# A change to a kernel

A Trainium2 kernel in Tile for eight cores. Each change is traced through the code before it is run; then its result is given, and at the end why.

## The reference

~~~python
import jax, jax.numpy as jnp
from jax import lax
import numpy as np
D_MODEL = 1024
BATCH = 1
SEQ = 1024
DEPTH = 1
HEAD_DIM = 64
RET_HEADS = 8
DSA_HEADS = 8
RET_WIDTH = RET_HEADS * HEAD_DIM
DSA_WIDTH = DSA_HEADS * HEAD_DIM
MIX_WIDTH = RET_WIDTH + DSA_WIDTH
IDX_HEADS = 8
IDX_DIM = 64
TOPK_MAX = 256
RET_CHUNK = 128
Q_BLOCK = 128
D_FF = 2816
CONV_WIDTH = 3
ROPE_THETA = 10000.0
EPS = 1e-6
IN_SIZES = (RET_WIDTH, RET_WIDTH, RET_WIDTH, RET_WIDTH,
            DSA_WIDTH, HEAD_DIM, HEAD_DIM,
            IDX_HEADS * IDX_DIM, IDX_DIM, IDX_HEADS)
IN_WIDTH = 4 * RET_WIDTH + DSA_WIDTH + 2 * HEAD_DIM + IDX_HEADS * IDX_DIM + IDX_DIM + IDX_HEADS
kernel_name = "hymba_retention_dsa_convglu_sandwich"
def rms_norm(x, g):
    xf = x.astype(jnp.float32)
    y = xf * lax.rsqrt(jnp.mean(xf * xf, axis=-1, keepdims=True) + EPS)
    return (y * g.astype(jnp.float32)).astype(x.dtype)
def rope_tables(seq_len, dim):
    inv = ROPE_THETA ** (-jnp.arange(0, dim, 2, dtype=jnp.float32) / dim)
    ang = jnp.arange(seq_len, dtype=jnp.float32)[:, None] * inv[None, :]
    return jnp.cos(ang), jnp.sin(ang)
def apply_rope(x, cos, sin):
    shape = (cos.shape[0],) + (1,) * (x.ndim - 3) + (cos.shape[1],)
    c = cos.reshape(shape)
    s = sin.reshape(shape)
    xf = x.astype(jnp.float32)
    x1, x2 = jnp.split(xf, 2, axis=-1)
    return jnp.concatenate([x1 * c - x2 * s, x2 * c + x1 * s], axis=-1).astype(x.dtype)
def split_columns(p):
    pts, acc = [], 0
    for n in IN_SIZES[:-1]:
        acc += n
        pts.append(acc)
    return jnp.split(p, pts, axis=-1)
def retention(q, k, v, gate):
    B, S, H, d = q.shape
    C = RET_CHUNK
    N = S // C
    f32 = jnp.float32
    log_g = jnp.log(1.0 - 2.0 ** (-5.0 - jnp.arange(H, dtype=f32)))
    qf = q.astype(f32).reshape(B, N, C, H, d)
    kf = (k.astype(f32) * d ** -0.5).reshape(B, N, C, H, d)
    vf = v.astype(f32).reshape(B, N, C, H, d)
    pos = jnp.arange(C, dtype=f32)
    diff = pos[:, None] - pos[None, :]
    decay_in = jnp.where(diff >= 0, jnp.exp(log_g[:, None, None] * jnp.maximum(diff, 0.0)), 0.0)
    scores = jnp.einsum('bnchd,bnmhd->bnhcm', qf, kf) * decay_in[None, None]
    inner = jnp.einsum('bnhcm,bnmhd->bnchd', scores, vf)
    zeta = jnp.exp(log_g[:, None] * (C - 1.0 - pos)[None, :])
    chunk_state = jnp.einsum('bnmhk,hm,bnmhv->bnhkv', kf, zeta, vf)
    chunk_decay = jnp.exp(log_g * C)[None, :, None, None]
    def step(R, s):
        return chunk_decay * R + s, R
    _, prev = lax.scan(step, jnp.zeros((B, H, d, d), f32), jnp.moveaxis(chunk_state, 1, 0))
    prev = jnp.moveaxis(prev, 0, 1)
    xi = jnp.exp(log_g[:, None] * (pos + 1.0)[None, :])
    cross = jnp.einsum('bnchk,bnhkv,hc->bnchv', qf, prev, xi)
    o = (inner + cross).reshape(B, S, H, d)
    o = o * lax.rsqrt(jnp.mean(o * o, axis=-1, keepdims=True) + EPS)
    o = o * jax.nn.silu(gate.astype(f32).reshape(B, S, H, d))
    return o.reshape(B, S, H * d).astype(q.dtype)
def dsa_attention(q, k, v, qi, ki, wi):
    B, S, H, d = q.shape
    k_sel = min(TOPK_MAX, S // 4)
    NB = S // Q_BLOCK
    wi = wi * (IDX_HEADS ** -0.5 * IDX_DIM ** -0.5)
    def to_blocks(a):
        return jnp.moveaxis(a.reshape((B, NB, Q_BLOCK) + a.shape[2:]), 1, 0)
    key_pos = jnp.arange(S, dtype=jnp.int32)
    def block_fn(args):
        qb, qib, wib, blk = args
        t = blk * Q_BLOCK + jnp.arange(Q_BLOCK, dtype=jnp.int32)
        rel = jax.nn.relu(jnp.einsum('bthe,bse->bths', qib, ki))
        iscore = jnp.einsum('bths,bth->bts', rel, wib).astype(jnp.float32)
        causal = key_pos[None, :] <= t[:, None]
        iscore = jnp.where(causal[None], iscore, -jnp.inf)
        _, sel = lax.top_k(iscore, k_sel)
        valid = sel <= t[None, :, None]
        k_g = jax.vmap(lambda kb, ib: kb[ib])(k, sel)
        v_g = jax.vmap(lambda vb, ib: vb[ib])(v, sel)
        logits = jnp.einsum('bthd,btkd->bhtk', qb, k_g).astype(jnp.float32) * d ** -0.5
        logits = jnp.where(valid[:, None], logits, -1e30)
        p = jax.nn.softmax(logits, axis=-1).astype(v.dtype)
        return jnp.einsum('bhtk,btkd->bthd', p, v_g)
    out = lax.map(block_fn, (to_blocks(q), to_blocks(qi), to_blocks(wi),
                             jnp.arange(NB, dtype=jnp.int32)))
    return jnp.moveaxis(out, 0, 1).reshape(B, S, H * d)
def causal_dwconv(h, w, b):
    S = h.shape[1]
    hp = jnp.pad(h, ((0, 0), (CONV_WIDTH - 1, 0), (0, 0)))
    y = b
    for j in range(CONV_WIDTH):
        y = y + hp[:, j:j + S] * w[j]
    return y
def setup_float32(seed: int = 0) -> dict:
    key = jax.random.key(0)
    ks = jax.random.split(key, 11)
    f32 = jnp.float32
    nrm = lambda k, shape, scale: jax.random.normal(k, shape, f32) * scale
    gain = lambda k: 1.0 + 0.02 * jax.random.normal(k, (DEPTH, D_MODEL), f32)
    return {
        "x": jax.random.normal(ks[0], (BATCH, SEQ, D_MODEL), f32),
        "mix_norm_pre": gain(ks[1]),
        "mix_norm_post": gain(ks[2]),
        "w_in": nrm(ks[3], (DEPTH, D_MODEL, IN_WIDTH), D_MODEL ** -0.5),
        "w_out": nrm(ks[4], (DEPTH, MIX_WIDTH, D_MODEL), MIX_WIDTH ** -0.5),
        "ffn_norm_pre": gain(ks[5]),
        "ffn_norm_post": gain(ks[6]),
        "w_up": nrm(ks[7], (DEPTH, D_MODEL, 2 * D_FF), D_MODEL ** -0.5),
        "conv_w": nrm(ks[8], (DEPTH, CONV_WIDTH, 2 * D_FF), CONV_WIDTH ** -0.5),
        "conv_b": nrm(ks[9], (DEPTH, 2 * D_FF), 0.01),
        "w_down": nrm(ks[10], (DEPTH, D_FF, D_MODEL), D_FF ** -0.5),
    }
def reference_float32(x, mix_norm_pre, mix_norm_post, w_in, w_out, ffn_norm_pre, ffn_norm_post,
              w_up, conv_w, conv_b, w_down):
    B, S, _ = x.shape
    cos_h, sin_h = rope_tables(S, HEAD_DIM)
    cos_i, sin_i = rope_tables(S, IDX_DIM)
    h = x
    for l in range(DEPTH):
        hn = rms_norm(h, mix_norm_pre[l])
        proj = hn @ w_in[l]
        rq, rk, rv, rg, aq, ak, av, iq, ik, iw = split_columns(proj)
        rq = apply_rope(rq.reshape(B, S, RET_HEADS, HEAD_DIM), cos_h, sin_h)
        rk = apply_rope(rk.reshape(B, S, RET_HEADS, HEAD_DIM), cos_h, sin_h)
        rv = rv.reshape(B, S, RET_HEADS, HEAD_DIM)
        ret_out = retention(rq, rk, rv, rg)
        aq = apply_rope(aq.reshape(B, S, DSA_HEADS, HEAD_DIM), cos_h, sin_h)
        ak = apply_rope(ak, cos_h, sin_h)
        iq = apply_rope(iq.reshape(B, S, IDX_HEADS, IDX_DIM), cos_i, sin_i)
        ik = apply_rope(ik, cos_i, sin_i)
        att_out = dsa_attention(aq, ak, av, iq, ik, iw)
        mixed = jnp.concatenate([ret_out, att_out], axis=-1) @ w_out[l]
        h = h + rms_norm(mixed, mix_norm_post[l])
        hn = rms_norm(h, ffn_norm_pre[l])
        up = causal_dwconv(hn @ w_up[l], conv_w[l], conv_b[l])
        g, u = jnp.split(up, 2, axis=-1)
        ffn = (jax.nn.silu(g) * u) @ w_down[l]
        h = h + rms_norm(ffn, ffn_norm_post[l])
    return h
_drawn_inputs = setup_float32
def setup_float32(seed=0):
    import zlib
    import numpy as np
    out = dict(_drawn_inputs(seed))
    spreads = {}
    factors = {'mix_norm_post': 3.387, 'ffn_norm_pre': 3.242, 'ffn_norm_post': 4.76, 'conv_b': 6.842}
    for name, (base, spread) in spreads.items():
        noise = np.random.default_rng([zlib.crc32(name.encode()), seed]).standard_normal(out[name].shape)
        drawn = base * np.exp(spread * noise) if base else spread * noise
        out[name] = __import__('jax').numpy.asarray(drawn.astype(out[name].dtype))
    for name, factor in factors.items():
        out[name] = (out[name] * factor).astype(out[name].dtype)
    return out
def setup_inputs():
    return {k: jnp.asarray(v).astype(jnp.bfloat16) for k, v in setup_float32(0).items()}
def reference(**inputs):
    out = reference_float32(**{k: v.astype(jnp.float32) for k, v in inputs.items()})
    return jax.tree.map(lambda v: v.astype(jnp.bfloat16), out)
~~~

## The kernel

This version passes the check below. Parts that the changes do not touch are left out, as marked.

~~~python
import contextlib
import numpy as np
import ml_dtypes
import concourse.bass as bass
from concourse import mybir
from concourse.replica_groups import PhysicalAddress, get_dma_mask_from_physical, logical_to_physical_core_id
BF = mybir.dt.bfloat16
F16 = mybir.dt.float16
F32 = mybir.dt.float32
ALU = mybir.AluOpType
ACT = mybir.ActivationFunctionType
PSUM = bass.MemoryType.PSUM
GROUP = [list(range(8))]
ROUNDS = 7
HALF = -512.0
NEG = -1e30
# ... lines 17 to 27 stand in the diff
    inv = np.float32(10000.0) ** (-np.arange(0, 64, 2, dtype=np.float32) / np.float32(64))
    ang = np.arange(1024, dtype=np.float32)[:, None] * inv[None]
    lg = np.log(1.0 - 2.0 ** (-5.0 - np.arange(8, dtype=np.float64)))
    loc = np.arange(128, dtype=np.float64)
    p = np.arange(128)
    rows = np.zeros((1024, C_END), np.float32)
    for n in range(8):
        sl = slice(n * 128, (n + 1) * 128)
        t = 128 * (p // 16) + 16 * n + p % 16
        rows[sl, C_COS:C_COS + 32] = np.cos(ang[t])
        rows[sl, C_SIN:C_SIN + 32] = np.sin(ang[t])
        rows[sl, C_POS] = t
        rows[sl, C_BRK] = 1.0 / np.maximum(t + 1 - 255, 1.0)
        rows[sl, C_BRK + 1] = 1.0 / 256
        rows[sl, C_CAP] = np.where(t < 256, -5.5e4, 3e38)
        rows[sl, C_EI:C_EI + 16] = p[:, None] % 16 == np.arange(16)
        rows[sl, C_GS:C_GS + 8] = p[:, None] // 16 == np.arange(8)
        rows[sl, C_COC:C_COC + 32] = np.cos(ang[sl])
# ... lines 46 to 57 stand in the diff
            c = C_W + (s * ROUNDS + r) * 5
            rows[:, c:c + 3] = sign * w
            rows[:, c + 3] = -sign * w * (0.75 * i if r + 2 < ROUNDS else 0.5)
            if r + 1 == ROUNDS:
                rows[:, c:c + 4] = 2 * w, 0, 0, -2 * w
    return rows
def root_of(arm):
# ... lines 65 to 75 left out
def kernel(tc, ins, outs):
    nc = tc.nc
    out = outs[0]
    PE, V, A, G, S = nc.tensor, nc.vector, nc.scalar, nc.gpsimd, nc.sync
    tab_d = nc.inline_tensor(_tables(), name="rowtab")
    idh_d = nc.inline_tensor(np.eye(128, dtype=np.float16), name="identh")
    idb_d = nc.inline_tensor(np.eye(128).astype(ml_dtypes.bfloat16), name="identb")
    def after(inst, earlier, cls=mybir.DependencyClass.Sync):
# ... lines 84 to 94 left out
    ORD = {mybir.EngineType.PE, mybir.EngineType.Activation, mybir.EngineType.DVE, mybir.EngineType.SP, mybir.EngineType.Pool}
    with contextlib.ExitStack() as es:
        cst = es.enter_context(tc.tile_pool(name="cst", bufs=1))
        wk = es.enter_context(tc.tile_pool(name="wk", bufs=1))
        at_cm = tc.tile_pool(name="at", bufs=1)
        at = at_cm.__enter__()
        ps_cm = tc.tile_pool(name="ps", bufs=1, space=PSUM)
# ... lines 102 to 104 left out
        def big():
            return ps.tile([128, 1024], F32, name="big", tag="big", bufs=2)
        def sm(dt=F32):
            return ps.tile([128, 512] if dt == F32 else [128, 1024], dt, name="sm", tag="sm", bufs=4)
        A.preload_act_table_set("natural_log_exp_and_others")
        xc = at.tile([128, 1024], BF, name="xc")
        S.dma_start(out=xc[:], in_=ins["x"][0])
        xb = wk.tile([128, 1024], BF, name="xb")
# ... lines 113 to 120 left out
        gb = cst.tile([128, 4, 1024], BF, name="gb")
        A.dma_start(out=gb[:, 0], in_=ins["mix_norm_pre"][0:1, :].to_broadcast([128, 1024]))
        idh = cst.tile([128, 128], F16, name="idh")
        A.dma_start(out=idh[:], in_=idh_d[:, :])
        tab = cst.tile([128, C_END], F32, name="tab")
        S.dma_start(out=tab[:], in_=tab_d[bass.ds(pid * 128, 128), :])
        w_in = ins["w_in"][0].rearrange("(k p) c -> p k c", p=128)
        wi = wk.tile([128, 8, 3272], BF, name="wi", tag="wbig")
# ... lines 129 to 135 stand in the diff
        V.memset(eps6[:, 1:2], 1e-19)
        V.memset(eps6[:, 2:3], 0.01)
        fz = at.tile([128, 512], BF, name="fz")
        V.memset(fz[:], 0.0)
        iot = at.tile([128, 1024], F32, name="iot", tag="t4", bufs=3)
        G.iota(iot[:], [[1, 1024]], base=0, channel_multiplier=0, allow_small_or_imprecise_dtypes=True)
        iotp = at.tile([128, 128], F32, name="iotp")
        G.iota(iotp[:], [[1, 128]], base=0, channel_multiplier=-1, allow_small_or_imprecise_dtypes=True)
        def warm(n, lhs, rhs):
            f = sm()
            for _ in range(n):
                PE.matmul(f[:], lhs, rhs, start=True, stop=True)
        def rstd(ss, n, k, name):
            t = wk.tile([128, k], F32, name=name + "a")
            A.activation(t[:], ss, ACT.Ln, scale=1.0 / n, bias=eps6[:, 0:1])
            r = wk.tile([128, k], F32, name=name + "r")
            last = A.activation(r[:], t[:], ACT.Exp, scale=-0.5)
            return r, last
        def t4(src, k0):
            p = sm(F16)
            for k in range(4):
                PE.transpose(p[:, k * 128:(k + 1) * 128], src[:, (k0 + k) * 128:(k0 + k + 1) * 128], idh[:])
            return p[:, 0:512].rearrange("p (k r) -> p k r", k=4)
        warm(11, fz[:, 0:128], fz[:])
        junk = at.tile([128, 1024], BF, name="junk", tag="pr", bufs=2)
        ss0 = at.tile([128, 2], F32, name="ss0")
        A.activation(junk[:], xc[:], ACT.Square, accum_out=ss0[:, 0:1])
        xg = at.tile([128, 1024], F32, name="xg", tag="t4", bufs=3)
        V.tensor_tensor(xg[:], xc[:], gb[:, 0], ALU.mult)
        r0, _ = rstd(ss0[:, 0:1], 1024, 1, "r0")
        xs = at.tile([128, 1024], F16, name="xs", tag="t2b", bufs=2)
        hTc = at.tile([128, 8, 128], F16, name="hTc")
        for c in range(2):
            V.tensor_scalar(xs[:, c * 512:(c + 1) * 512], xg[:, c * 512:(c + 1) * 512], r0[:], None, ALU.mult)
        for c in range(2):
            V.tensor_copy(hTc[:, 4 * c:4 * c + 4, :], t4(xs, 4 * c))
        xg2 = at.tile([128, 1024], F32, name="xg2", tag="t4", bufs=3)
        G.tensor_tensor(xg2[:], xb[:], gb[:, 0], ALU.mult)
        A.activation(junk[:], xb[:], ACT.Square, accum_out=ss0[:, 1:2])
        r02, _ = rstd(ss0[:, 1:2], 1024, 1, "r02")
        xs2 = at.tile([128, 1024], F16, name="xs2", tag="t2b", bufs=2)
        hTs = at.tile([128, 8, 128], F16, name="hTs")
        warm(3, fz[:, 0:128], fz[:])
        def proj(dst, c0, n, h=None):
            h = hTs if h is None else h
            for k in range(8):
                PE.matmul(dst, h[:, k, :], wi[:, k, c0:c0 + n], start=(k == 0), stop=(k == 7))
        tabs = (tab[:, C_COS:C_COS + 32], tab[:, C_SIN:C_SIN + 32])
        tabc = (tab[:, C_COC:C_COC + 32], tab[:, C_SIC:C_SIC + 32])
        def rope_mul(E, src, H, name, tag, bufs, cs):
            t1 = at.tile([128, H, 2, 32], F32, name=name + "t1", tag=tag, bufs=bufs)
            t2 = at.tile([128, H, 2, 32], F32, name=name + "t2", tag=tag, bufs=bufs)
            for t, tb in ((t1, cs[0]), (t2, cs[1])):
                tb = tb.unsqueeze(1).unsqueeze(1) if len(tb.shape) == 2 else tb.unsqueeze(2)
                E.tensor_tensor(t[:], src, tb.to_broadcast([128, H, 2, 32]), ALU.mult)
            return t1[:], t2[:]
        def rope_add(E, dst, t12):
            t1, t2 = t12
            E.tensor_tensor(dst[:, :, 0:32], t1[:, :, 0], t2[:, :, 1], ALU.subtract)
            E.tensor_tensor(dst[:, :, 32:64], t1[:, :, 1], t2[:, :, 0], ALU.add)
        def halves(p):
# ... lines 197 to 204 stand in the diff
        for c in range(2):
            A.activation(xs2[:, c * 512:(c + 1) * 512], xg2[:, c * 512:(c + 1) * 512], ACT.Copy, scale=r02[:])
        ks2 = at.tile([128, 2, 64], F16, name="ks2")
        rope_add(V, ks2, rope_mul(V, halves(pk[:, 0:128]), 2, "kr", "t2k", 3, tabc))
        pay = at.tile([128, 192], F16, name="pay")
        A.copy(pay[:, 128:192], pk[:, 128:192])
        pkt = sm(F16)
        PE.transpose(pkt[:, 0:128], ks2[:].rearrange("p a b -> p (a b)"), idh[:])
        payw = A.copy(pay[:, 0:128], pkt[:, 0:128])
        for c in range(2):
            V.tensor_copy(hTs[:, 4 * c:4 * c + 4, :], t4(xs2, 4 * c))
        ev = at.tile([128, 8, 192], F16, name="ev")
        with tc.collective(replica_groups=GROUP, shared_outs=[ev[:]], sems=1) as cc:
            (recv,) = cc.sems
            inc = cc.remote_dma_broadcast_einops(ev[:], pay[:], remote_sem=recv, repeat="R p f -> S p R f")
            cc.wait_inc(recv, inc, acquire=[ev[:]])
        rtab = []
        for w, col in ((0, C_XI), (1, C_KAP)):
            cs = []
            for a in range(2):
                t = at.tile([128, 8, 32], F32, name=f"rtab{w}{a}")
                G.tensor_tensor(t[:], tabc[a].unsqueeze(1).to_broadcast([128, 8, 32]),
                                tab[:, col:col + 8].unsqueeze(2).to_broadcast([128, 8, 32]), ALU.mult)
                cs.append(t[:])
# ... lines 229 to 235 stand in the diff
        for k in range(0, 8, 2):
            bulk(wo[:, k:k + 2], w_out[:, k:k + 2])
        for i, nm in ((1, "mix_norm_post"), (2, "ffn_norm_pre"), (3, "ffn_norm_post")):
            bulk(gb[:, i], ins[nm][0:1, :].to_broadcast([128, 1024]))
        idb = cst.tile([128, 128], BF, name="idb")
        bulk(idb[:], idb_d[:, :])
        cA = cst.tile([88, 128], BF, name="cA")
        bulk(cA[0:44, :], ins["conv_b"][0].rearrange("(t p) -> t p", p=128))
        bulk(cA[44:88, :], ins["conv_w"][0, 2].rearrange("(t p) -> t p", p=128))
        cB = cst.tile([88, 128], BF, name="cB")
# ... lines 246 to 249 left out
        wus = [None] * NCH
        def load_up(ci, pool, behind=None):
            tgu = pool.tile([128, 2, 8, 256], BF, name=f"wu{ci}", tag=f"wu{ci}")
            for gu in range(2):
                c0 = 2816 * gu + ci * 256
                bulk(tgu[:, gu], w_up[:, :, c0:c0 + 256], behind=behind)
            wus[ci] = tgu
# ... lines 257 to 262 stand in the diff
                PE.transpose(p[:, j * 128:(j + 1) * 128], src[:, 2 * (j0 + j):2 * (j0 + j) + 2].rearrange("p a b -> p (a b)"), idh[:])
            return p[:, 0:256].rearrange("p (j r) -> p j r", j=2)
        def pe_t4(src):
            p = sm(F16)
            for j in range(4):
                PE.transpose(p[:, j * 128:(j + 1) * 128], src[:, 2 * j:2 * j + 2].rearrange("p a b -> p (a b)"), idh[:])
            return p[:, 0:512].rearrange("p (j r) -> p j r", j=4)
        piw = sm()
        proj(piw[:, 0:8], 3264, 8)
        iws = at.tile([128, 8], F32, name="iws")
        V.tensor_copy(iws[:], piw[:, 0:8])
        pq = []
        for c in range(2):
            pq.append(sm())
            proj(pq[c][:, 0:256], 2688 + 256 * c, 256)
        maskb = at.tile([128, 1024], BF, name="maskb", tag="mb")
        wmx = at.tile([128, 1], F32, name="wmx")
        V.tensor_reduce(wmx[:], iws[:], mybir.AxisListType.X, ALU.max, apply_absolute_value=True)
        V.tensor_scalar(wmx[:], wmx[:], 128.0, 1e-20, ALU.mult, ALU.add)
        V.reciprocal(wmx[:], wmx[:])
# ... lines 283 to 295 stand in the diff
                PE.transpose(p[0:64, h * 128:(h + 1) * 128], iqs[:, 4 * c + h], idh[:])
            (V.tensor_copy if c == 0 else A.copy)(iqT[0:64].rearrange("p g h i -> p h g i")[:, 4 * c:4 * c + 4],
                                                  p[0:64, 0:512].rearrange("p (h g i) -> p h g i", h=4, g=8))
        rqs = at.tile([128, 16, 64], F16, name="rqs")
        rv = at.tile([128, 8, 64], F16, name="rv")
        rg = at.tile([128, 512], F32, name="rg", tag="t2b", bufs=2)
# ... lines 302 to 308 stand in the diff
        of = at.tile([128, 8, 64], F32, name="of", tag="t2b", bufs=2)
        st = {}
        def project(c0, h=hTc):
            p = sm()
            proj(p[:], c0, 512, h)
            return p
        def side(w, p):
# ... lines 316 to 330 stand in the diff
            side(0, project(0))
        def step_aq():
            p = project(2048, hTs)
            rf = at.tile([128, 512], F32, name="rf", tag="rf", bufs=2)
            A.copy(rf[:], p[:])
            rope_add(G, aqs, rope_mul(G, halves(rf[:]), 8, "ar", "t2k", 3, tabs))
        def step_aqT(c):
            p = sm(F16)
            for h in range(4):
                PE.transpose(p[64:128, h * 128:(h + 1) * 128], aqs[:, 4 * c + h], idh[:])
            A.copy(aqT[64:128].rearrange("p g h i -> p h g i")[:, 4 * c:4 * c + 4],
                   p[64:128, 0:512].rearrange("p (h g i) -> p h g i", h=4, g=8))
        def step_logits():
            st["lp"] = [logits(0), logits(1)]
        def step_g():
            st["pg"] = project(1536)
        def step_gcopy():
            p = st["pg"]
            A.copy(rg[:], p[:])
            A.activation(eg[:], p[:], ACT.Exp, scale=-1.0)
            G.tensor_scalar(eg[:], eg[:], 1e30, 1.0, ALU.min, ALU.add)
        def step_gate():
            A.activation(eg[:], eg[:], ACT.Ln)
            A.activation(eg[:], eg[:], ACT.Exp, scale=-1.0)
            G.tensor_tensor(eg[:], eg[:], rg[:], ALU.mult)
        def step_state():
            pst = sm()
            for j in range(4):
# ... lines 359 to 366 stand in the diff
                                                     remote_sem=recv, repeat="R p f -> S p R f")
                cc.wait_inc(recv, inc, acquire=[sev[:]])
        def step_kT():
            A.copy(rT[:, 1], pe_t4(rqs[:, 8:16]))
        def step_qT():
            A.copy(rT[:, 0], pe_t4(rqs[:, 0:8]))
        def step_scores(half):
            scr = sm()
            lo = 64 * half
            for j in range(4):
                PE.matmul(scr[:, j * 128:(j + 1) * 128], rT[lo:lo + 64, 1, j, :], rT[lo:lo + 64, 0, j, :], start=True, stop=True)
            hs = slice(4 * half, 4 * half + 4)
# ... lines 379 to 390 stand in the diff
                PE.matmul(po[:, j * 128:(j + 1) * 128], rT[:, 0, j, :], prev[:, j, :], start=True, stop=False)
                for half in range(2):
                    h = 2 * j + half
                    PE.matmul(po[:, h * 64:(h + 1) * 64], sc0[:, half * 4 + j, :], rv[:, h, :], start=False, stop=(half == 1))
            A.copy(of[:], heads(po))
            o2 = at.tile([128, 8, 64], F32, name="o2", tag="t2k", bufs=3)
            A.activation(o2[:], heads(po), ACT.Square)
            G.tensor_tensor(of[:], of[:], eg[:].rearrange("p (h d) -> p h d", h=8), ALU.mult)
            st["o2"] = o2
        def step_norm():
            oss = at.tile([128, 8], F32, name="oss")
            V.tensor_reduce(oss[:], st["o2"][:], mybir.AxisListType.X, ALU.add)
            rr, _ = rstd(oss[:], 64, 8, "rr_")
            ros = at.tile([128, 8, 64], F16, name="ros", tag="iqr")
            G.tensor_tensor(ros[:], of[:], rr[:].unsqueeze(2).to_broadcast([128, 8, 64]), ALU.mult)
            with tc.collective(replica_groups=GROUP, shared_outs=[rosr[:]], sems=1) as cc:
                (recv,) = cc.sems
                inc = cc.remote_dma_broadcast_einops(rosr[:].rearrange("p h d -> p (h d)").rearrange_multi_partition("(r i) f -> r i f", r=8),
# ... lines 409 to 445 stand in the diff
                A.activation(ra[:, 0:w], sp[:, 0:w], ACT.Relu, scale=0.125)
            else:
# ... lines 448 to 457 stand in the diff
                masks()
            if u >= 2:
                weigh(u - 2)
        weigh(len(half_units) - 2)
        weigh(len(half_units) - 1)
        isc = at.tile([128, 1024], F16, name="isc")
        ssq = at.tile([128, 3], F32, name="ssq")
        for c in range(2):
            sl = slice(c * 512, (c + 1) * 512)
            A.activation(junk[:, sl], scp[c], ACT.Square, accum_out=ssq[:, c:c + 1])
        V.tensor_tensor(isc[:, 0:512], scp[0], maskb[:, 0:512], ALU.add)
        V.tensor_tensor(ssq[:, 2:3], ssq[:, 0:1], ssq[:, 1:2], ALU.add)
        V.tensor_tensor(isc[:, 512:1024], scp[1], maskb[:, 512:1024], ALU.add)
        l2 = at.tile([128, 2], F32, name="l2")
        A.activation(l2[:], tab[:, C_BRK:C_BRK + 2], ACT.Ln, scale=ssq[:, 2:3], bias=eps6[:, 1:2])
        sq2 = at.tile([128, 2], F32, name="sq2")
        A.activation(sq2[:], l2[:], ACT.Exp, scale=0.5, bias=eps6[:, 2:3])
        aqs = at.tile([128, 8, 64], F16, name="aqs")
        w0 = at.tile([128, 1], F32, name="w0")
        V.tensor_tensor(w0[:], sq2[:, 0:1], sq2[:, 1:2], ALU.add)
        W = at.tile([128, 3, ROUNDS + 1, 5], F32, name="W")
        V.tensor_scalar(W[:, :, 0:ROUNDS], tab[:, C_W:C_W + 15 * ROUNDS].rearrange("p (s r c) -> p s r c", s=3, c=5), w0[:], None, ALU.mult)
        V.scalar_tensor_tensor(W[:, 1, 0, 4:5], W[:, 1, 0, 0:1], 2.0, sq2[:, 0:1], ALU.mult, ALU.add)
        V.scalar_tensor_tensor(W[:, 0, 0, 4:5], W[:, 0, 0, 0:1], 1.0, sq2[:, 0:1], ALU.mult, ALU.subtract)
        V.scalar_tensor_tensor(W[:, 2, 0, 4:5], W[:, 2, 0, 0:1], 3.0, sq2[:, 0:1], ALU.mult, ALU.subtract)
        junk2 = at.tile([128, 1024], BF, name="junk2", tag="pr", bufs=2)
        o3 = at.tile([128, 3, 5], F32, name="o3")
# ... lines 485 to 496 stand in the diff
            for g, c0, n, off in UNITS[u]:
# ... lines 498 to 509 stand in the diff
            pt = sm(F16)
            for b in range(0, n, 128):
                PE.transpose(pt[:, b:b + 128], prs[u][:, b:b + 128], idh[:])
            pT = at.tile([128, 1024], F16, name="pT", tag="pT", bufs=2)
            V.tensor_copy(pT[:, 0:n], pt[:, 0:n])
            pTs[u] = pT
        def values(u):
            if u == 0:
# ... lines 518 to 542 stand in the diff
            if quad:
                A.activation(junk2[:], isc[:], ACT.Sign, bias=W[:, 1, r, 4:5], accum_out=CC[:, r, 1:2])
                count(r, 2)
            for step in gaps[r]:
                step()
            for s in ((1, 0, 2) if r + 2 < ROUNDS else (0,)):
                V.scalar_tensor_tensor(o3[:, s], CC[:, r], HALF, W[:, s, r], ALU.is_ge, ALU.mult, accum_out=W[:, s, r + 1, 4:5])
        thr = at.tile([128, 1], F32, name="thr")
        V.tensor_scalar(thr[:], W[:, 0, ROUNDS, 4:5], tab[:, C_CAP:C_CAP + 1], None, ALU.min)
        V.tensor_scalar(selb[:], isc[:], thr[:], NEG, ALU.is_lt, ALU.mult)
        retT = wk.tile([128, 4, 128], F16, name="retT")
        attT = wk.tile([128, 4, 128], F16, name="attT")
        def step_retT():
            V.tensor_copy(retT[:], pe_t4(rosr))
        def outp(ks):
            for k in ks:
                lh = retT[:, k, :] if k < 4 else attT[:, k - 4, :]
                for c in range(2):
                    PE.matmul(pm[c], lh, wo[:, k, c * 512:(c + 1) * 512], start=(k == 0), stop=(k == 7))
        masked(0, st["lp"][0])
# ... lines 563 to 580 stand in the diff
            if u >= 2:
                att_t(u - 2)
        pm = [big(), big()]
        pm = [p[:, 0:512] for p in pm]
        values(4)
        scale_out(4)
        att_t(3)
# ... lines 588 to 590 left out
        for c in range(2):
            for k in range(4, 8):
                PE.matmul(pm[c], attT[:, k - 4, :], wo[:, k, c * 512:(c + 1) * 512], start=False, stop=(k == 7))
        at_cm.__exit__(None, None, None)
        ff = es.enter_context(tc.tile_pool(name="ff", bufs=1, reuse_waits="tile"))
        wd = wk.tile([128, 22, 1024], BF, name="wd", tag="wbig")
# ... lines 597 to 600 left out
        HALVES = (slice(0, 512), slice(512, 1024))
        junkf = ff.tile([128, 1024], BF, name="junkf")
        def row_sum(name, srcs):
            ss = ff.tile([128, 3], F32, name=name)
            for c in range(2):
                A.activation(junkf[:, HALVES[c]], srcs[c], ACT.Square, accum_out=ss[:, c:c + 1])
            return ss
        def total(ss):
            V.tensor_tensor(ss[:, 2:3], ss[:, 0:1], ss[:, 1:2], ALU.add)
            return ss[:, 2:3]
        ss1 = row_sum("ss1", pm)
        warm(3, idb[:], wo[:, 0, 0:512])
        warm(4, idb[:], junkf[:, HALVES[0]])
        warm(4, idb[:], junkf[:, HALVES[1]])
        t1 = ff.tile([128, 1024], F32, name="t1", tag="f4", bufs=2)
# ... lines 616 to 618 left out
        r1, _ = rstd(tot1, 1024, 1, "r1")
# ... lines 620 to 664 left out
        pf_pool = es.enter_context(tc.tile_pool(name="pf", bufs=1, space=PSUM, reuse_waits="tile"))
# ... lines 666 to 670 left out
        for j in range(22):
# ... lines 672 to 689 left out
            sg = ff.tile([128, 128], F32, name="sg", tag="sg", bufs=4)
# ... lines 691 to 710 left out
        r3, _ = rstd(tot3, 1024, 1, "r3")
        PIECES = ((0, 384), (384, 640))
        obs, oevs = [], []
        for i, (c0, n) in enumerate(PIECES):
# ... lines 715 to 717 left out
        for i, (c0, n) in enumerate(PIECES):
# ... lines 719 to 733 left out
        for i, (c0, n) in enumerate(PIECES):
# ... lines 735 to 738 left out
~~~

## The check

Each version is built for the chip and then run in the instruction-level simulator with its race detector on. The run must end, and the outputs must be finite and agree with the reference within bounds. A version can fail by a data race, a semaphore race, a deadlock, NaN or inf, wrong values, a read of memory that it has not written, or a refusal by the build. The simulator fills memory that was never written with NaN and refuses most reads of bytes that still belong to an earlier tile. Tile gives a tile its slot at its first write; tiles of one tag take their slots in the order in which the code first writes them, while other ready work may be reordered; a deadlock over slots is found when the kernel is built.

## Change 1, to the kernel above

~~~diff
--- before.py
+++ after.py
@@ -17,11 +17,12 @@
 HIDDEN = -6e4
 C_COS, C_SIN, C_POS, C_BRK, C_CAP, C_EI, C_GS, C_W = 0, 32, 64, 65, 67, 68, 84, 92
 C_COC = C_W + 15 * ROUNDS
-C_SIC, C_XI, C_KAP, C_COEF, C_END = C_COC + 32, C_COC + 64, C_COC + 72, C_COC + 80, C_COC + 112
-UNITS = (((7, 0, 512, 0), (7, 512, 512, 512)), ((6, 0, 512, 0), (6, 512, 384, 512), (0, 0, 128, 896)),
-         ((5, 0, 512, 0), (5, 512, 256, 512), (1, 0, 256, 768)), ((4, 0, 512, 0), (4, 512, 128, 512), (2, 0, 384, 640)),
+C_SIC, C_XI, C_KAP, C_UP, C_DN, C_MSK, C_END = C_COC + 32, C_COC + 64, C_COC + 72, C_COC + 80, C_COC + 84, C_COC + 88, C_COC + 95
+UNITS = (((7, 0, 512, 0), (7, 512, 512, 512)), ((0, 0, 128, 0), (6, 0, 384, 128), (6, 384, 512, 512)),
+         ((1, 0, 256, 0), (5, 0, 256, 256), (5, 256, 512, 512)), ((2, 0, 384, 0), (4, 0, 128, 384), (4, 128, 512, 512)),
          ((3, 0, 512, 0),))
-SPANS = (((7, 0, 1024),), ((6, 0, 896), (0, 896, 128)), ((5, 0, 768), (1, 768, 256)), ((4, 0, 640), (2, 640, 384)), ((3, 0, 512),))
+SPANS = (((7, 0, 1024),), ((0, 0, 128), (6, 128, 896)), ((1, 0, 256), (5, 256, 768)), ((2, 0, 384), (4, 384, 640)), ((3, 0, 512),))
+SLOT = {7: 0, 0: 1, 6: 2, 1: 3, 5: 4, 2: 5, 4: 6, 3: 7}
 def input_shard_spec():
     return {"x": (None, ("core_a", "core_b", "hbm"), None)}
 def _tables():
@@ -46,12 +47,12 @@
         rows[sl, C_SIC:C_SIC + 32] = np.sin(ang[sl])
         rows[sl, C_XI:C_XI + 8] = np.exp(lg[None] * (loc[:, None] + 1.0))
         rows[sl, C_KAP:C_KAP + 8] = np.exp(-lg[None] * (loc[:, None] + 1.0)) * 64 ** -0.5
-        for m in range(n):
-            for pr in range(4):
-                for half in range(2):
-                    c = np.exp(lg[2 * pr + half] * 128.0 * (n - m))
-                    a = n * 128 + half * 64
-                    rows[a:a + 64, C_COEF + m * 4 + pr] = c
+        for pr in range(4):
+            for half in range(2):
+                a = n * 128 + half * 64
+                rows[a:a + 64, C_UP + pr] = np.exp(-lg[2 * pr + half] * 128.0 * n)
+                rows[a:a + 64, C_DN + pr] = np.exp(lg[2 * pr + half] * 128.0 * n)
+        rows[sl, C_MSK:C_MSK + n] = 1.0
     for r in range(ROUNDS):
         w = 4.0 ** -(r + 1)
         for s, (sign, i) in enumerate(((1, 1), (-1, 2), (1, 3))):
@@ -129,7 +130,7 @@
         pida = A.partition_id()
         bulk(wi[:, :, 3200:3272], w_in[:, :, 3200:3272])
         bulk(wi[:, :, 2560:2688], w_in[:, :, 2560:2688])
-        for c0 in (2688, 2944, 512):
+        for c0 in (2688, 2944):
             bulk(wi[:, :, c0:c0 + 256], w_in[:, :, c0:c0 + 256])
         eps6 = cst.tile([128, 3], F32, name="eps6")
         V.memset(eps6[:, 0:1], 1e-6)
@@ -197,8 +198,10 @@
             return p.rearrange("p (h t d) -> p h t d", t=2, d=32)
         def heads(p):
             return p[:, 0:512].rearrange("p (h d) -> p h d", h=8)
+        iqT = at.tile([128, 8, 8, 16], F16, name="iqT", tag="iqs0")
         wg = at.tile([128, 1152], F16, name="wg", tag="wg")
         G.memset(wg[:], 0.0)
+        G.memset(iqT[64:128], 0.0)
         pk = sm()
         proj(pk[:, 0:64], 3200, 64, hTc)
         proj(pk[:, 64:192], 2560, 128, hTc)
@@ -229,7 +232,7 @@
             rtab.append(cs)
         rep = at.tile([128, 8, 8, 16], BF, name="rep")
         G.tensor_copy(rep[:], idh[:].rearrange("p (g i) -> p g i", g=8).unsqueeze(2).to_broadcast([128, 8, 8, 16]))
-        for i, c0 in enumerate((768, 2048, 2304, 1024, 1280, 0, 256, 1536, 1792)):
+        for i, c0 in enumerate((512, 768, 2048, 2304, 1024, 1280, 0, 256, 1536, 1792)):
             bulk(wi[:, :, c0:c0 + 256], w_in[:, :, c0:c0 + 256], behind=payw if i == 0 else None)
         wo = cst.tile([128, 8, 1024], BF, name="wo")
         w_out = ins["w_out"][0].rearrange("(k p) c -> p k c", p=128)
@@ -257,6 +260,15 @@
         NRES = 4
         for ci in range(NRES):
             load_up(ci, cst)
+        CC = at.tile([128, ROUNDS, 5], F32, name="CC")
+        G.memset(CC[:], 1.0)
+        prev = at.tile([128, 4, 128], F16, name="prev")
+        G.memset(prev[:], 0.0)
+        dgm = at.tile([128, 7, 128], F16, name="dgm")
+        G.tensor_tensor(dgm[:], idh[:].unsqueeze(1).to_broadcast([128, 7, 128]),
+                        tab[:, C_MSK:C_MSK + 7].unsqueeze(2).to_broadcast([128, 7, 128]), ALU.mult)
+        aqT = at.tile([128, 8, 8, 16], F16, name="aqT")
+        G.memset(aqT[0:64], 0.0)
         def pe_t2(src, j0):
             p = sm(F16)
             for j in range(2):
@@ -283,13 +295,10 @@
         V.tensor_scalar(iws[:], iws[:], wmx[:], None, ALU.mult)
         ei = tab[:, C_EI:C_EI + 16].unsqueeze(1).to_broadcast([128, 8, 16])
         gs = at.tile([128, 8], F16, name="gs")
-        V.tensor_copy(gs[:], tab[:, C_GS:C_GS + 8])
-        lw = at.tile([128, 8, 16], F16, name="lw", tag="t1k", bufs=2)
-        V.tensor_tensor(lw[:], ei, iws[:].unsqueeze(2).to_broadcast([128, 8, 16]), ALU.mult)
+        lw = at.tile([128, 8, 16], F16, name="lw", tag="t2k", bufs=3)
         iqs = at.tile([128, 8, 64], F16, name="iqs", tag="iqr")
-        iqT = at.tile([128, 8, 8, 16], F16, name="iqT", tag="iqs0")
         def half_rope(c):
-            rope_add(V, iqs[:, 4 * c:4 * c + 4], rope_mul(V, halves(pq[c][:, 0:256]), 4, f"qr{c}", "t1k", 2, tabs))
+            rope_add(V, iqs[:, 4 * c:4 * c + 4], rope_mul(V, halves(pq[c][:, 0:256]), 4, f"qr{c}", "t1k", 4, tabs))
         def half_turn(c):
             p = sm(F16)
             for h in range(4):
@@ -302,7 +311,6 @@
         eg = at.tile([128, 512], F32, name="eg")
         spay = at.tile([128, 4, 64], BF, name="spay")
         sev = at.tile([128, 8, 4, 64], BF, name="sev")
-        aqT = at.tile([128, 8, 8, 16], F16, name="aqT")
         rT = at.tile([128, 2, 4, 128], F16, name="rT")
         sc0 = at.tile([128, 8, 128], F16, name="sc0", tag="iqs0")
         rosr = at.tile([128, 8, 64], F16, name="rosr")
@@ -316,15 +324,9 @@
             rf = at.tile([128, 512], F32, name="rf", tag="rf", bufs=2)
             A.copy(rf[:], p[:])
             rope_add(G, rqs[:, 8 * w:8 * w + 8], rope_mul(G, halves(rf[:]), 8, f"rr{w}", "t2k", 3, rtab[w]))
-        def make_dgc():
-            dgc = at.tile([128, 28, 128], F16, name="dgc")
-            for c in range(4):
-                G.tensor_tensor(dgc[:, 7 * c:7 * c + 7], idh[:].unsqueeze(1).to_broadcast([128, 7, 128]),
-                            tab[:, C_COEF + 7 * c:C_COEF + 7 * c + 7].unsqueeze(2).to_broadcast([128, 7, 128]), ALU.mult)
-            return dgc
         def step_k():
+            pkk = project(512)
             side(1, pkk)
-            st["dgc"] = make_dgc()
         def step_v():
             A.copy(rv[:], heads(project(1024)))
         def step_q():
@@ -359,8 +361,9 @@
                 PE.matmul(pst[:, j * 128:(j + 1) * 128], rqs[:, 8 + 2 * j:10 + 2 * j].rearrange("p a b -> p (a b)"),
                           rv[:, 2 * j:2 * j + 2].rearrange("p a b -> p (a b)"), start=True, stop=True)
             pst3 = pst[:, 0:512].rearrange("p (j d) -> p j d", j=4)
-            A.copy(spay[0:64], pst3[0:64, :, 0:64])
-            A.copy(spay[64:128], pst3[64:128, :, 64:128])
+            for half in range(2):
+                q = slice(64 * half, 64 * half + 64)
+                V.tensor_tensor(spay[q], pst3[q, :, q], tab[q, C_UP:C_UP + 4].unsqueeze(2).to_broadcast([64, 4, 64]), ALU.mult)
             with tc.collective(replica_groups=GROUP, shared_outs=[sev[:]], sems=1) as cc:
                 (recv,) = cc.sems
                 inc = cc.remote_dma_broadcast_einops(sev[:].rearrange("p r j d -> p r (j d)"), spay[:].rearrange("p j d -> p (j d)"),
@@ -379,12 +382,12 @@
             V.tensor_tensor(sc0[:, hs], scr[:].rearrange("p (h c) -> p h c", h=4), c01[:].unsqueeze(1).to_broadcast([128, 4, 128]), ALU.mult)
         def step_prev():
             pp = sm()
-            for j in range(4):
-                for m in range(7):
-                    PE.matmul(pp[:, j * 64:(j + 1) * 64], st["dgc"][:, m * 4 + j, :], sev[:, m, j, :], start=(m == 0), stop=(m == 6))
+            for m in range(7):
+                PE.matmul(pp[:, 0:256], dgm[:, m], sev[:, m].rearrange("p j d -> p (j d)"), start=(m == 0), stop=(m == 6))
             pp3 = pp[:, 0:256].rearrange("p (j d) -> p j d", j=4)
-            A.copy(prev[0:64, :, 0:64], pp3[0:64])
-            A.copy(prev[64:128, :, 64:128], pp3[64:128])
+            for half in range(2):
+                q = slice(64 * half, 64 * half + 64)
+                V.tensor_tensor(prev[q, :, q], pp3[q], tab[q, C_DN:C_DN + 4].unsqueeze(2).to_broadcast([64, 4, 64]), ALU.mult)
         def step_out():
             po = sm()
             for j in range(4):
@@ -409,37 +412,39 @@
                                                      ros[:].rearrange("p h d -> p (h d)").rearrange_multi_partition("(s i) f -> s i f", s=8),
                                                      remote_sem=recv, rearrange="R S i f -> S R i f")
                 cc.wait_inc(recv, inc, acquire=[rosr[:]])
+        warm(2, fz[:, 0:128], fz[:])
         half_rope(0)
+        half_rope(1)
+        half_turn(0)
+        warm(2, fz[:, 0:128], fz[:])
+        half_turn(1)
+        V.tensor_copy(gs[:], tab[:, C_GS:C_GS + 8])
+        V.tensor_tensor(lw[:], ei, iws[:].unsqueeze(2).to_broadcast([128, 8, 16]), ALU.mult)
         pw = sm()
         PE.matmul(pw[:, 0:8], lw[:].rearrange("p h i -> p (h i)"), gs[:], start=True, stop=True)
-        warm(6, fz[:, 0:128], fz[:])
-        half_turn(0)
-        half_rope(1)
-        pkk = sm()
-        proj(pkk[:, 0:512], 512, 512, hTc)
-        half_turn(1)
-        step_k()
+        warm(4, fz[:, 0:128], fz[:])
         V.tensor_tensor(wg[:, 0:1152].rearrange("p (g s) -> p g s", s=144)[:, :, 0:16], ei,
                         pw[:, 0:8].unsqueeze(2).to_broadcast([128, 8, 16]), ALU.mult)
         c01 = cst.tile([128, 128], F16, name="c01")
         def masks():
             V.tensor_scalar(maskb[:], iot[:], tab[:, C_POS:C_POS + 1], HIDDEN, ALU.is_gt, ALU.mult)
             V.tensor_scalar(c01[:], iotp[:], 0.0, None, ALU.is_ge)
-        CC = at.tile([128, ROUNDS, 5], F32, name="CC")
-        G.memset(CC[:], 1.0)
-        prev = at.tile([128, 4, 128], F16, name="prev")
-        G.memset(prev[:], 0.0)
         scp = [big()[:, 0:512], big()[:, 0:512]]
         half_units = [tuple(sg for sg in u if (sg[3] < 512) == (half == 0)) for u in UNITS for half in range(2)]
         half_units = [u for u in half_units if u]
-        last_of = {sg[1] // 512: (n, sg[0]) for n, u in enumerate(half_units) for sg in u}
+        pieces = []
+        for n, u in enumerate(half_units):
+            for g, c0, k, off in u:
+                cuts = [c0] + [512] * (c0 < 512 < c0 + k) + [c0 + k]
+                pieces += [(n, g, a, b - a, off % 512 + a - c0) for a, b in zip(cuts, cuts[1:])]
+        last_of = {a // 512: (n, g) for n, g, a, k, off in pieces}
         rls = {}
-        def blocks(lo, c0, n):
-            return ev[lo:lo + 64, c0 // 128:(c0 + n) // 128, 0:128]
+        def blocks(c0, n):
+            return ev[:, c0 // 128:(c0 + n) // 128, 0:128]
         def score(u):
             sp = sm()
             for g, c0, n, off in half_units[u]:
-                PE.matmul(sp[:, off % 512:off % 512 + n], iqT[0:64, g].rearrange("p h i -> p (h i)"), blocks(0, c0, n), start=True, stop=True)
+                PE.matmul(sp[:, off % 512:off % 512 + n], iqT[:, g].rearrange("p h i -> p (h i)"), blocks(c0, n), start=True, stop=True)
             w = sum(sg[2] for sg in half_units[u])
             ra = at.tile([128, 512], F16, name="rl", tag="rl", bufs=6)
             if u % 2 == 0:
@@ -448,10 +453,11 @@
                 V.tensor_scalar(ra[:, 0:w], sp[:, 0:w], 0.0, 0.125, ALU.max, ALU.mult)
             rls[u] = ra
         def weigh(u):
-            for g, c0, n, off in half_units[u]:
-                b, o = c0 // 512, c0 % 512
-                PE.matmul(scp[b][:, o:o + n], wg[:, g * 128:(g + 1) * 128], rls[u][:, off % 512:off % 512 + n],
-                          start=(g == 7), stop=(last_of[b] == (u, g)))
+            for n, g, c0, k, off in pieces:
+                if n == u:
+                    b, o = c0 // 512, c0 % 512
+                    PE.matmul(scp[b][:, o:o + k], wg[:, g * 128:(g + 1) * 128], rls[u][:, off:off + k],
+                              start=(g == 7), stop=(last_of[b] == (u, g)))
         for u in range(len(half_units)):
             score(u)
             if u == 3:
@@ -485,12 +491,12 @@
         mn = at.tile([128, 8], F32, name="mn")
         den = at.tile([128, 8], F32, name="den")
         rden = at.tile([128, 8], F32, name="rden")
-        ats = at.tile([128, 8, 2, 64], F16, name="ats", tag="wg")
+        ats = at.tile([128, 8, 64], F16, name="ats", tag="wg")
         selb = at.tile([128, 1024], BF, name="selb", tag="mb")
         def logits(u):
             lp = big()
             for g, c0, n, off in UNITS[u]:
-                PE.matmul(lp[:, off:off + n], aqT[64:128, g].rearrange("p h i -> p (h i)"), blocks(64, c0, n), start=(off % 512 == 0), stop=False)
+                PE.matmul(lp[:, off:off + n], aqT[:, g].rearrange("p h i -> p (h i)"), blocks(c0, n), start=(off % 512 == 0), stop=False)
             return lp
         lms, prs, pTs = {}, {}, {}
         def masked(u, lp):
@@ -498,12 +504,12 @@
                 PE.matmul(lp[:, off:off + n], rep[:, g].rearrange("p h i -> p (h i)"), selb[:, c0:c0 + n], start=False, stop=((off + n) % 512 == 0))
             lm = at.tile([128, 1024], F32, name="lm", tag="t4", bufs=3)
             for g, off, w in SPANS[u]:
-                V.tensor_scalar(lm[:, off:off + w], lp[:, off:off + w], -0.125, 3e38, ALU.mult, ALU.min, accum_out=mn[:, g:g + 1])
+                V.tensor_scalar(lm[:, off:off + w], lp[:, off:off + w], -0.125, 3e38, ALU.mult, ALU.min, accum_out=mn[:, SLOT[g]:SLOT[g] + 1])
             lms[u] = lm
         def expo(u):
             pr = at.tile([128, 1024], F16, name="pr", tag="pr", bufs=2)
             for g, off, w in SPANS[u]:
-                A.activation(pr[:, off:off + w], lms[u][:, off:off + w], ACT.Exp, bias=mn[:, g:g + 1], scale=-1.0, accum_out=den[:, g:g + 1])
+                A.activation(pr[:, off:off + w], lms[u][:, off:off + w], ACT.Exp, bias=mn[:, SLOT[g]:SLOT[g] + 1], scale=-1.0, accum_out=den[:, SLOT[g]:SLOT[g] + 1])
             prs[u] = pr
         def turn(u):
             n = sum(w for _, _, w in SPANS[u])
@@ -518,25 +524,32 @@
                 st["pav"] = sm()
             for g, off, w in SPANS[u]:
                 for b in range(w // 128):
-                    PE.matmul(st["pav"][:, g * 64:(g + 1) * 64], pTs[u][:, off + b * 128:off + (b + 1) * 128], ev[:, b, 128:192],
+                    PE.matmul(st["pav"][:, SLOT[g] * 64:(SLOT[g] + 1) * 64], pTs[u][:, off + b * 128:off + (b + 1) * 128], ev[:, b, 128:192],
                               start=(b == 0), stop=(b == w // 128 - 1))
         def scale_out(u):
-            for g, _, _ in SPANS[u]:
-                V.reciprocal(rden[:, g:g + 1], den[:, g:g + 1])
-                V.tensor_scalar(ats[:, g], st["pav"][:, g * 64:(g + 1) * 64].unsqueeze(1).to_broadcast([128, 2, 64]), rden[:, g:g + 1], None, ALU.mult)
+            a = SLOT[SPANS[u][0][0]]
+            b = a + len(SPANS[u])
+            V.reciprocal(rden[:, a:b], den[:, a:b])
+            V.tensor_tensor(ats[:, a:b], st["pav"][:, a * 64:b * 64].rearrange("p (n d) -> p n d", d=64),
+                            rden[:, a:b].unsqueeze(2).to_broadcast([128, b - a, 64]), ALU.mult)
         def att_t(u):
             p = sm(F16)
-            for n, (g, _, _) in enumerate(SPANS[u]):
-                PE.transpose(p[:, n * 128:(n + 1) * 128], ats[:, g].rearrange("p t d -> p (t d)"), idh[:])
-            for n, (g, _, _) in enumerate(SPANS[u]):
-                q = p[:, n * 128:(n + 1) * 128].rearrange("p (j t i) -> p t j i", t=2, i=16)
-                for par, E in ((0, V.tensor_copy), (1, A.copy)):
-                    hp_ = slice(64 * par, 64 * par + 64)
-                    E(attT[hp_, :, 16 * g:16 * g + 16], q[hp_, par])
-        gaps = [(step_aq,), (step_v,), (step_state,), (step_q,), (lambda: step_aqT(0),), (lambda: step_aqT(1), step_g),
-                (step_logits, step_gcopy, step_kT, step_qT)]
+            gs_ = [g for g, _, _ in SPANS[u]]
+            for n, g in enumerate(gs_):
+                for par in range(2):
+                    PE.transpose(p[64 * par:64 * par + 64, n * 128:(n + 1) * 128], ats[:, SLOT[g]], idh[:])
+            a4 = attT[:].rearrange("p j (g i) -> p j g i", i=16)
+            step = gs_[-1] - gs_[0] if len(gs_) > 1 else 1
+            for par in range(2):
+                q = slice(64 * par, 64 * par + 64)
+                A.copy(a4[q, :, gs_[0]:gs_[-1] + 1:step],
+                       p[q, 0:128 * len(gs_)].rearrange("p (g j t i) -> p t j g i", t=2, i=16, j=4)[:, par])
+        step_k()
+        gaps = [(step_aq,), (step_v,), (step_state,), (step_q,), (lambda: step_aqT(0),), (lambda: step_aqT(1), step_g, lambda: warm(6, idh[:], hTc[:, 0:4])),
+                (step_logits, step_gcopy, step_kT, step_qT, step_prev)]
+        junk3 = at.tile([128, 1024], BF, name="junk3", tag="wg")
         def count(r, s):
-            V.tensor_scalar(junk[:], isc[:], W[:, s, r, 4:5], -768.0, ALU.is_ge, ALU.add, accum_out=CC[:, r, s:s + 1])
+            V.tensor_scalar((junk3 if s else junk)[:], isc[:], W[:, s, r, 4:5], -768.0, ALU.is_ge, ALU.add, accum_out=CC[:, r, s:s + 1])
         for r in range(ROUNDS):
             quad = r + 1 < ROUNDS
             count(r, 0)
@@ -563,18 +576,17 @@
         expo(0)
         masked(1, st["lp"][1])
         step_scores(0)
+        expo(1)
         step_scores(1)
-        step_gate()
-        expo(1)
-        steps = {0: (step_prev,), 1: (step_out,), 2: (step_norm,), 3: (), 4: ()}
+        steps = {0: (step_out,), 1: (step_gate,), 2: (step_norm,), 3: (), 4: ()}
         for u in range(5):
+            if u + 2 < 5:
+                masked(u + 2, logits(u + 2))
             turn(u)
             if u + 2 < 5:
-                masked(u + 2, logits(u + 2))
+                expo(u + 2)
             for step in steps[u]:
                 step()
-            if u + 2 < 5:
-                expo(u + 2)
             if u:
                 values(u - 1)
                 scale_out(u - 1)
~~~

### Trace

1. Hunks, in order.
   - Constants: `C_COEF` becomes `C_UP`, `C_DN` and `C_MSK`. `UNITS` and `SPANS` are reordered and `SLOT` is added.
   - Tables: the state coefficient is split into an up part, a down part and a 0/1 mask.
   - Loads: columns 512:768 of `wi` move later.
   - `iqT` (tag `iqs0`) is made earlier with rows 64:128 zeroed.
   - `CC`, `prev` and `aqT` are made earlier, with `aqT` rows 0:64 zeroed, and `dgm` is added.
   - `lw` moves to tag `t2k`, and `t1k` goes from 2 to 4 buffers.
   - `dgc` is removed. `step_k` projects for itself and is called later.
   - `step_state` and `step_prev` scale on the Vector engine.
   - Index scores and logits contract over 128 partitions, and `weigh` cuts pieces at key 512.
   - `mn`, `den`, `pav` and `ats` are indexed by `SLOT`. `scale_out` and `att_t` are rewritten.
   - `junk3` takes tag `wg`.
   - `step_prev` moves into the last gap. `step_gate` moves from before the unit loop to `steps[1]`, and `step_out` to `steps[0]`.

2. Table split. The old coefficient was exp(lg·128·(n−m)). Sender m now multiplies by exp(−lg·128·m) and receiver n by exp(lg·128·n), and the product is the same. The largest up factor is head 0 at n = 7: lg ≈ −0.0317, giving exp(28.4) ≈ 2e12, which bf16 and fp32 both hold. `C_MSK:C_MSK + n` leaves ones exactly for m < n. `C_END` is `C_COC + 95`, and 88 plus 7 columns fits. Rows `a:a+64` carry head 2·pr+half, matching `pst3[q, :, q]`, whose column half belongs to the same head.

3. `step_prev`: are the seven matmuls one clean group? `pp[:, 0:256]` is 1024 bytes of one bank, with start at m = 0 and stop at m = 6. `dgm[:, m]` is the identity times the mask, written by GpSimd from `idh` and `tab` before any read. The Vector multiply takes one PSUM input (`pp3[q]`) and one SBUF input, which is legal. `prev` off-diagonal blocks stay zero from `G.memset(prev[:], 0.0)`. This holds.

4. Full contraction: does anything unwritten enter? `iqT[64:128]` is zeroed by `G.memset` and `iqT[0:64]` is written by `half_turn`. `aqT[0:64]` is zeroed, and `step_aqT` writes 64:128. `ev` columns 0:128 hold finite keys on all partitions. Zero rows times finite keys add 0. `sc0` shares tag `iqs0`, but its first write comes in `step_scores`, long after the last `score`.

5. Units and pieces. There are nine half units.
   - First trip: (7,0,512) and (7,512,512) open the two `scp` banks with `start=(g == 7)`.
   - Middle: (6,384,512,512) is cut into keys 384:512 at offset 0 and 512:896 at offset 128, each inside one bank.
   - Last: bank 0 ends with n = 8, g = 3, and bank 1 with n = 7, g = 4 (keys 512:640). `last_of` gives those pairs.
   - In `logits`, segment (0,0,128,0) starts the bank. Segment (6,0,384,128) has start False onto cleared bits and so overwrites, by the flag rule the Trainium skill gives in "PSUM — Partial Sum Buffer".

6. `SLOT`. For unit 1, `a = 1, b = 3` covers groups 0 and 6. Unit 2 covers 3:5 with groups 1 and 5, unit 3 covers 5:7 with groups 2 and 4, and unit 4 covers 7:8 with group 3. In `values`, groups in the `pav` bank run one after another, so a later start clears bits but not finished data.

7. `att_t`. Transposing `ats[:, SLOT[g]]` of [128, 64] gives [64, 128], at partitions 0:64 and at 64:128. Columns are h·16+i with h = 2j+t, so `(g j t i)` picks heads of parity `par` into chunk j. The stepped slice for [0, 6] is 0:7:6, two groups; for [1, 5] it is 1:6:4, also two. Source and destination are both [64, 4, G, 16].

8. Slots.
   - `wg`, then `junk3` (2048 bytes inside 2304), then `ats`: the first writes come in that order and each predecessor's users come earlier in the code.
   - `t1k` has four tiles for four buffers. `lw` is the third `t2k` tile and is released by the `pw` matmul before `step_k` needs slots.
   - In the unit loop, `masked(2, ...)` needs the `big` slot that `masked(0)` has read, and `lm` 2 is the third buffer. `expo(2)` follows `turn(0)`, which frees `pr` 0.
   - `sm`: `pav` is held, and the other three slots turn over. No cycle appears.
   - Space: `dgc` gave up 7168 bytes per partition for `dgm`'s 1792, and `t1k` adds 2048, a net fall.

9. `step_k`. `pkk = project(512)` is written before `side(1, pkk)`, and columns 512:1024 of `wi` are now loaded by the later list, in front of this read in program order. The rotated keys reach `rqs` before `step_state` in gap 2. `warm(6, idh[:], hTc[:, 0:4])` moves 512 columns into a 512-wide bank, with both operands long written.

10. Order of the gate: who writes `eg` before `step_out` reads it? `step_gcopy` in gap 6 writes `A.activation(eg[:], p[:], ACT.Exp, scale=-1.0)` and then `G.tensor_scalar(eg[:], eg[:], 1e30, 1.0, ALU.min, ALU.add)`, so `eg` = 1 + exp(−g). `step_gate` turns this into silu: `Ln`, `Exp` with scale −1, then times `rg`, giving g / (1 + exp(−g)). `step_out` ends with `G.tensor_tensor(of[:], of[:], eg[:].rearrange("p (h d) -> p h d", h=8), ALU.mult)`, a line no hunk touches.

11. The removed call `step_gate()` stood before the unit loop, so `step_out` used to see silu. Now `steps = {0: (step_out,), 1: (step_gate,), 2: (step_norm,), ...}`. At u = 0 `step_out` multiplies by 1 + exp(−g), and at u = 1 `step_gate` rewrites `eg`. Could something read `eg` later and repair this? `step_norm` uses `st["o2"]`, `of` and `rr`, not `eg`. Could tracking run the gate first? Dependencies follow the order traced, so `step_gate`'s writes are held behind `step_out`'s read. The access is ordered, so it is not a race; the old value is read on every schedule.

12. Size of the error. g is about unit normal, so at g = 1 the factor is 1.37 instead of 0.73, and at g = −1 it is 3.7 instead of −0.27. Every retention output changes in size, and its sign changes for every negative gate. `ros` is the row-normalised output times at most around a hundred, finite in fp16. It goes through `rosr`, `retT` and `outp` into half of the mixed sum, and the post norm does not undo it.

13. Ranking. Slots, banks, masks and `SLOT` indices come out consistent. A builder objection to the stepped slice in `att_t` is only possible; the printed lines do not show one. The misplaced `step_gate` is certain on every schedule and yields finite but wrong outputs. The run is expected to end cleanly and miss the reference.

Verdict before the run: it gives wrong values (chance of passing: 4 in 100).

### Result

The version gave wrong values.

~~~text
AssertionError: relative error 1.377453e+00 > 2e-2
assert 1.3774530989267302 < 0.02
~~~

## Trying a fix

Steps 10 to 12 of the trace found this fault. The 1.377453 against the bound 2e-2 is the error of outputs whose retention half took `eg` before `step_gate`. The repair tried here puts the gate ahead of `step_out`; exchanging the first two entries of `steps` does so.

~~~diff
--- before.py
+++ after.py
@@ -579,5 +579,5 @@
         expo(1)
         step_scores(1)
-        steps = {0: (step_out,), 1: (step_gate,), 2: (step_norm,), 3: (), 4: ()}
+        steps = {0: (step_gate,), 1: (step_out,), 2: (step_norm,), 3: (), 4: ()}
         for u in range(5):
             if u + 2 < 5:
~~~

`step_out` now reads silu at u = 1, as in the first kernel, and `step_norm` still follows at u = 2. `step_gate` takes no new tile, and `po` is again taken after `turn(1)` and before `pav`, so three `sm` slots stay for turnover. The remaining risk is a second wrong value that the gate hid; the `SLOT` indices, the cut pieces and the layout of `attT` recount correctly, so that weighs little. Chance of passing: 90 in 100.

The patched version passed the check.

The run confirms that with `step_gate` ahead of `step_out` all outputs stay within the bounds and no second fault shows; the patched version was not run on a chip. The patch cures the fault. It gives up the change's earlier `step_out`, which is back at u = 1 as before the change. By the code, `(step_gate, step_out)` at u = 0 would keep it there, but no run tested that.

## Why change 1 failed

The deciding rule comes from the code and from Tile's tracking of accesses: the traced order sets which value of an in-place buffer a read meets. Tile keeps exactly that order, even a wrong one.

Before the change, the call `step_gate()` ahead of the unit loop protected the product in `step_out`, which then ran at u = 1. On a chip the same arithmetic would be wrong.

The trace in hindsight. Steps 10 and 11 decided it: `eg` is "1 + exp(−g)" when `step_out` reads it, and the rewrite comes at u = 1, on every schedule.

Step 12 overstates in "Every retention output changes in size". The used factor 1 + exp(−g) equals silu(g) where g = (1 + exp(−g))², near g = 1.5, where both are about 1.22.

The result is an ordinary value error, so step 8's "No cycle appears" holds and step 13's doubt about a refusal of the stepped slice is settled: the version built and ran to the end. The patched version keeps that slice and passes.

To carry over. When a change reorders deferred step functions that update a buffer in place, list for each read which stage of that buffer's value it now meets; Tile preserves the order as written, including a wrong one.
